# A change to a kernel

A Trainium2 kernel in raw Bass. Each change is traced through the code before it is run; then its result is given, and at the end why.

## The inputs

From the reference program:

~~~python
D_MODEL = 1024
BATCH = 1
SEQ = 256
DEPTH = 2
D_RNN = D_MODEL
N_LRU_BLOCKS = 8
LRU_BLOCK = D_RNN // N_LRU_BLOCKS
CONV_WIDTH = 4
CONV_PAD_LEFT = 1
LRU_C = 8.0
HEAD_DIM = 64
HEADS_PER_GROUP = 4
WINDOWS = (128, 512, 2048)
DILATIONS = (1, 4, 16)
N_GROUPS = len(WINDOWS)
N_ATT_HEADS = N_GROUPS * HEADS_PER_GROUP
ATT_WIDTH = N_ATT_HEADS * HEAD_DIM
ATT_OUT = HEADS_PER_GROUP * HEAD_DIM
ROT_DIM = HEAD_DIM // 4
ROPE_THETA = 500000.0
BAND_BLOCK = 64
N_BRANCHES = 2
IN_WIDTH = 2 * D_RNN + 3 * ATT_WIDTH + N_BRANCHES * D_MODEL
D_FF = 2816
N_EXPERTS = 8
TOP_K = 2
D_EXPERT = 3584
N_DENSE = (DEPTH + 1) // 2
N_MOE = DEPTH // 2
RMS_EPS = 1e-6
kernel_name = "hybrid_rglru_dilated_attn_moe_encoder"
_drawn_inputs = setup_inputs
def setup_inputs(seed: int = 0) -> dict:
    key = jax.random.key(seed)
    ks = jax.random.split(key, 24)
    f32 = jnp.float32
    def nrm(k, shape, fan_in):
        return jax.random.normal(k, shape, f32) * (fan_in ** -0.5)
    u = jax.random.uniform(ks[10], (DEPTH, 2, D_RNN), f32, 0.9, 0.999)
    a0 = u ** (1.0 / LRU_C)
    lru_lambda = jnp.log(a0) - jnp.log1p(-a0)
    return {
        "x": jax.random.normal(ks[0], (BATCH, SEQ, D_MODEL), f32),
        "norm_mix_g": 1.0 + 0.02 * jax.random.normal(ks[1], (DEPTH, D_MODEL), f32),
        "w_in": nrm(ks[2], (DEPTH, D_MODEL, IN_WIDTH), D_MODEL),
        "conv_w": nrm(ks[3], (DEPTH, CONV_WIDTH, D_RNN), CONV_WIDTH),
        "conv_b": 0.02 * jax.random.normal(ks[4], (DEPTH, D_RNN), f32),
        "w_rgate": nrm(ks[5], (DEPTH, 2, N_LRU_BLOCKS, LRU_BLOCK, LRU_BLOCK), LRU_BLOCK),
        "b_rgate": 0.02 * jax.random.normal(ks[6], (DEPTH, 2, D_RNN), f32),
        "w_igate": nrm(ks[7], (DEPTH, 2, N_LRU_BLOCKS, LRU_BLOCK, LRU_BLOCK), LRU_BLOCK),
        "b_igate": 0.02 * jax.random.normal(ks[8], (DEPTH, 2, D_RNN), f32),
        "lru_lambda": lru_lambda,
        "w_proj_lru": nrm(ks[11], (DEPTH, D_RNN, D_MODEL), D_RNN),
        "w_proj_att": nrm(ks[12], (DEPTH, ATT_OUT, D_MODEL), ATT_OUT),
        "w_out": nrm(ks[13], (DEPTH, D_MODEL, D_MODEL), D_MODEL),
        "norm_ffn_g": 1.0 + 0.02 * jax.random.normal(ks[14], (DEPTH, D_MODEL), f32),
        "w_dense_gate": nrm(ks[15], (N_DENSE, D_MODEL, D_FF), D_MODEL),
        "w_dense_up": nrm(ks[16], (N_DENSE, D_MODEL, D_FF), D_MODEL),
        "w_dense_down": nrm(ks[17], (N_DENSE, D_FF, D_MODEL), D_FF),
        "w_router": nrm(ks[18], (N_MOE, D_MODEL, N_EXPERTS), D_MODEL),
        "w_exp_gate": nrm(ks[19], (N_MOE, N_EXPERTS, D_MODEL, D_EXPERT), D_MODEL),
        "w_exp_up": nrm(ks[20], (N_MOE, N_EXPERTS, D_MODEL, D_EXPERT), D_MODEL),
        "w_exp_down": nrm(ks[21], (N_MOE, N_EXPERTS, D_EXPERT, D_MODEL), D_EXPERT),
        "final_norm_g": 1.0 + 0.02 * jax.random.normal(ks[22], (D_MODEL,), f32),
    }
def setup_inputs(seed=0):
    import zlib
    import numpy as np
    out = dict(_drawn_inputs(seed))
    spreads = {}
    factors = {'b_rgate': 3.326, 'b_igate': 2.945, 'final_norm_g': 2.824}
    for name, (base, spread) in spreads.items():
        noise = np.random.default_rng([zlib.crc32(name.encode()), seed]).standard_normal(out[name].shape)
        drawn = base * np.exp(spread * noise) if base else spread * noise
        out[name] = __import__('jax').numpy.asarray(drawn.astype(out[name].dtype))
    for name, factor in factors.items():
        out[name] = (out[name] * factor).astype(out[name].dtype)
    return out
~~~

## The kernel

This version passes the check below. Parts that the changes do not touch are left out, as marked.

~~~python
from collections import deque
from contextlib import ExitStack
import numpy as np
import concourse.bass as bass
from concourse import mybir
F32 = mybir.dt.float32
F32R = mybir.dt.float32r
I32 = mybir.dt.int32
ALU = mybir.AluOpType
ACT = mybir.ActivationFunctionType
AX = mybir.AxisListType
P = 128
D = 1024
KT = D // P
T = 256
TB = T // P
DEPTH = 2
CB = 512
HEADS, SLOTS, GROUPS, DH = 12, 4, 3, 64
QK = 2 * HEADS * DH
VW = HEADS * DH
# ... lines 22 to 26 left out
F_DENSE, F_EXP, EXPERTS = 2816, 3584, 8
# ... lines 28 to 41 left out
DSTEPS = F_DENSE // CB
STRIP = 32
GROUPS_E = 3
CAP = STRIP * GROUPS_E
LANES = P // STRIP
UNITS_E = 2
LANE_W = F_EXP // (UNITS_E * LANES)
UNIT_W = LANES * LANE_W
UNIT_TILES = LANE_W // STRIP
UNIT_PARTS = 2 * KT
def dense_order():
    out = []
    for c in range(DSTEPS + 1):
        kind, parts = ("n", 2) if c < DSTEPS else ("h", 1)
        step = [((w, c), kind, i) for w in ("gate", "up") for i in range(parts)]
        out += sorted(step, key=lambda part: part[2]) if c == 0 else step
# ... lines 58 to 65 stand in the diff
N_IN = E_ORDER.index(("down", 0))
N_DOWN = E_PARTS - N_IN
AT_COMBINE = [2, 2, 4, 4]
WHOLE = N_DOWN // 4 * 4
HID_TURNS = TB * (P // STRIP) ** 2
PUT_OFF = 3
E_TURNS = 4
# ... lines 73 to 79 stand in the diff
def schedule():
    steps = []
# ... lines 82 to 130 left out
        for gap, gate in ((24.5, ("g1", 0)), (25, ("g1", 1)), (25.5, ("g0", 0)), (26, ("g0", 1))):
# ... lines 132 to 139 left out
        for g, (name, _, i) in enumerate(MIXER):
# ... lines 141 to 187 left out
    half_at, last_half, pair, freed, kinds = {}, {}, {}, {}, {}
# ... lines 189 to 208 left out
    turn, n = {}, 0
# ... lines 210 to 219 left out
HALF_AT, LAST_HALF, PAIR, FREED, KIND, TURN, N_TURN, N_HALF, HIGHS = tables()
# ... lines 221 to 226 left out
    place, value = [], []
# ... lines 228 to 247 left out
def build(nc, stream, e_in, e_down, gates_w, x_in, norms, consts_in, vecs_in, out, tokens, table):
    with ExitStack() as ctx:
        def keep(name, shape, dt=F32, into=ctx):
            return into.enter_context(nc.sbuf_tensor(name, shape, dt))
        def sem(name):
            return ctx.enter_context(nc.semaphore(name))
# ... lines 254 to 310 left out
        with ExitStack() as m:
# ... lines 312 to 322 left out
            yt = keep("yt", [P, CB], into=m)
# ... lines 324 to 326 left out
            index = keep("index", [P, 1], I32, m)
# ... lines 328 to 343 left out
            most_i = keep("most_i", [P, 2], I32, m)
            code = keep("code", [P, 4, TB, EXPERTS - 1], into=m)
# ... lines 346 to 351 stand in the diff
        sT = xn[:, :, :].rearrange("p b d -> p (b d)")[:, 0:4 * N_DOWN * STRIP].rearrange(
            "p (s d t) -> p s d t", s=4, d=N_DOWN)
        early = [bank[0][:, :], bank[1][:, :], bank[2][:, :]]
        late = [bank[3][:, :], mid[:, 0, :], mid[:, 1, :]]
# ... lines 356 to 358 left out
        high_0, high_1, low_0, low_1 = (spare[:, n, :] for n in range(4))
        iota = const[:, C_IOTA:C_IOTA + P]
        before = const[:, C_BEFORE:C_BEFORE + P]
# ... lines 362 to 391 left out
        used = sem("halves_used")
# ... lines 393 to 437 left out
        e_silu = sem("expert_silu")
        hid_turned = sem("hidden_turned_by_vector")
        hid_low = sem("hidden_remainder")
        e_hid = sem("expert_hidden")
        hT_turned = sem("hidden_turned")
        number_s = sem("token_numbers")
        rows_turned = sem("selection_turned")
# ... lines 445 to 450 stand in the diff
        index_ready = sem("row_numbers_ready")
        stored = sem("tokens_stored")
        rows_landed = sem("expert_rows_landed")
        g_turned = sem("expert_rows_turned")
# ... lines 455 to 457 left out
        g_ready = sem("gathered")
# ... lines 459 to 463 left out
        row_act = sem("output_rows_scalar_steps")
        row_dve = sem("output_rows_vector_steps")
# ... lines 466 to 529 left out
        U0 = N_HALF
        E_LAST = EXPERTS * E_PARTS
# ... lines 532 to 545 left out
        def is_last(pas, e):
            return pas == 0 and type(e) is int and e == EXPERTS - 1
# ... lines 548 to 551 left out
        def seven(pas, e):
            return pas == 0 and not is_last(pas, e)
        def gT_of(pas, e):
            return gTs[e % 2] if pas == 0 else gTs[0]
        def weights_of(pas, i, e):
            if pas:
                return raw[:, i % SLOW, :]
            if e or i >= R:
                return place_of(PLACE[e * E_PARTS + i])
            return raw[:, PLACE[i], :]
        def place_of(p):
            return extra[:, :] if p == WIDE else wide[:, p, :]
# ... lines 564 to 569 stand in the diff
                eng.wait_ge(landed[PLACE[m]], LANDED_AT[m])
            else:
                p = i % SLOW
                eng.wait_ge(landed[p], 16 * (LOADS[p] + (pas - 1) * E_LAST // SLOW + i // SLOW + 1)
                            + e * (16 * E_PARTS // SLOW))
# ... lines 575 to 580 left out
        def _(sp):
# ... lines 582 to 638 left out
        def _(pool):
# ... lines 640 to 666 left out
            def fetch(n, e):
                pool.wait_ge(index_ready, n + 1 + e)
                nc.gpsimd.indirect_dma_start(fetched[0:CAP, :], None, tokens,
                                             bass.IndirectOffsetOnAxis(ap=index[0:CAP, 0:1], axis=0)).then_inc(rows_landed, 16)
            for e in range(EXPERTS - 1):
# ... lines 672 to 683 stand in the diff
            pool.wait_ge(pick_ready, 2 * TB)
            for k in range(2):
# ... lines 686 to 708 left out
        def _(act):
# ... lines 710 to 914 left out
            def experts(pas):
                u0 = U0 + pas * E_LAST
                y0 = outputs_from(pas)
                q0 = pas * EXPERTS * UNITS_E
                def gathered():
                    if pas:
                        act.wait_ge(g_turned, TURNED_G * FETCHES[pas])
                    for j in range(2):
                        act.wait_ge(g_full, 2 * pas + j + 1)
                        nc.scalar.activation(gTs[0][:, 4 * j:4 * j + 4, :],
                                             late[1 + j][:, 0:4 * CAP].rearrange("p (k t) -> p k t", k=4),
                                             ACT.Copy).then_inc(g_ready, 1)
                def output(e):
                    act.wait_ge(y_blank, 2)
                    act.wait_ge(used, u0 + e * E_PARTS)
                    nc.scalar.activation(y_hi[0:CAP, xslice(0)], turn[0][0:CAP, :], ACT.Copy).then_inc(y_act, 1)
                    nc.scalar.activation(yt[0:2 * STRIP, :], turn[1][2 * STRIP:P, :], ACT.Copy).then_inc(y_act, 1)
                    nc.scalar.activation(yt[2 * STRIP:CAP, :], turn[0][CAP:P, :], ACT.Copy).then_inc(y_act, 1)
                    act.wait_ge(y_dve, 3 * y0 + 2 + e * 3)
                    act.wait_ge(y_act, 4 * y0 + 3 + e * 4)
                    nc.scalar.activation(y_hi[0:CAP, xslice(1)], yt[0:CAP, :], ACT.Copy).then_inc(y_act, 1)
# ... lines 936 to 953 stand in the diff
                gathered()
                for e in each_expert(act, pas):
                    if is_last(pas, e):
# ... lines 957 to 959 left out
                        output(e)
# ... lines 961 to 972 stand in the diff
            def last_quarter():
                act.wait_ge(gained, 2)
                act.wait_ge(rstd_ready, 2 * DEPTH + 2)
                nc.scalar.activation(xn[:, 1, xslice(1)], picked[:, 0, xslice(1)], ACT.Copy,
# ... lines 977 to 1009 left out
        def _(pe):
# ... lines 1011 to 1254 left out
            def strip(s_):
                return slice(STRIP * s_, STRIP * (s_ + 1))
            def experts(pas):
# ... lines 1258 to 1270 left out
                for e in each_expert(pe, pas):
                    put_off = []
                    owed_0, owed_1 = deque(), deque()
                    gT = gT_of(pas, e)
                    for i, (what, *which) in enumerate(E_ORDER):
# ... lines 1276 to 1284 left out
                        w_ = weights_of(pas, i, e)
                        if what == "in":
                            u, kt, m = which
                            if u == 0 and kt == 0:
                                pe.wait_ge(g_ready, 2 * pas + 1 + m)
# ... lines 1290 to 1303 stand in the diff
                            if i == N_IN and pas:
                                pe.wait_ge(summed, 4 * y0 + 4 + e * 4)
                            elif i == N_IN and e:
                                pe.wait_ge(row_act, ROW_ACT * e)
                                pe.wait_ge(row_dve, ROW_DVE * e)
                            d = which[0]
                            for u in range(UNITS_E):
                                if d == u * UNIT_TILES // 2:
                                    pe.wait_ge(hT_turned, GROUPS_E * (q0 + u + 1) + e * (GROUPS_E * UNITS_E))
                            first, last = i == N_IN, i == E_PARTS - 1
                            if seven(pas, e):
# ... lines 1315 to 1322 stand in the diff
                                                                for c in range(2))
                                owed_0.extend([(a31, b11), (a32, b21)])
# ... lines 1325 to 1354 stand in the diff
                                continue
                            h_ = hT[:, 2 * d:2 * d + 2, :].rearrange("p c t -> p (c t)")
                            for c in range(2):
                                n0, n1 = (w_[:, c * D + n * CB:c * D + (n + 1) * CB] for n in range(2))
# ... lines 1359 to 1395 left out
        def _(dve):
# ... lines 1397 to 1788 left out
            def experts(pas):
# ... lines 1790 to 1829 left out
                def add_picked():
                    for k in range(2):
                        for b in range(TB):
                            dve.wait_ge(pick_landed[2 * b + k], 16)
                            if k:
                                dve.wait_ge(picked_added, b + 1)
                            nc.vector.scalar_tensor_tensor(
                                out=x[:, b, :], in0=picked[:, 2 * b + k, :], scalar=pick[:, 2 + k, b:b + 1],
                                in1=x[:, b, :], op0=ALU.mult, op1=ALU.add).then_inc(picked_added, 1)
                c0 = ROUNDS[pas]
                def turn_fetched(e):
                    dve.wait_ge(rows_landed, 16 * (FETCHES[pas] + 1) + e * 16)
                    gT = gT_of(pas, e + 1)
                    for t_ in range(GROUPS_E):
                        own_ = fetched[STRIP * t_:STRIP * (t_ + 1), :].rearrange("p (k f) -> p k f", f=P)
                        for z in range(P // STRIP):
# ... lines 1846 to 1878 stand in the diff
                        for r in range(P // STRIP):
                            lanes = slice(STRIP * r, STRIP * (r + 1))
                            nc.vector.transpose(
                                rows[STRIP * j:STRIP * (j + 1), :].rearrange("p (b t) -> p b t", b=TB)[:, :, lanes],
                                sel[lanes, :, STRIP * j:STRIP * (j + 1)]).then_inc(rows_turned, 1)
                if pas:
                    dve.wait_ge(index_ready, FETCHES[pas])
                    select(slice(1, 2))
                turn_selection(c0 + 1, 0)
                dve.wait_ge(number_s, TB)
# ... lines 1889 to 1906 stand in the diff
                                                ALU.add).then_inc(row_dve, 1)
                        dve.wait_ge(row_stored, 16 * e)
                        dve.wait_ge(row_act, before_a + 11)
                        dve.wait_ge(row_dve, before_d + 3)
                        nc.vector.tensor_tensor(y_rows[0:CAP, xslice(0)], yt[0:CAP, :], low_1[0:CAP, :],
                                                ALU.add).then_inc(row_dve, 1)
                        dve.wait_ge(row_act, before_a + 12)
                        dve.wait_ge(row_dve, before_d + 4)
                        nc.vector.tensor_tensor(y_rows[0:CAP, xslice(1)], high_0[0:CAP, :], high_1[0:CAP, :],
                                                ALU.add).then_inc(row_dve, 1)
                    elif pas:
                        output(e)
                        for m in range(4):
                            add_output(t0 + m + 1 + e * E_TURNS, m // 2, m % 2, turn[m % 2][:, :],
                                       column(e))
                    dve.wait_ge(rows_turned, TURNED_G * (c0 + 1) + e * TURNED_G)
                    dve.wait_ge(selT_ready, 3)
                    nc.vector.tensor_copy(selT[0:CAP, :], rows[0:CAP, :]).then_inc(selT_ready, 1)
                    if not is_last(pas, e):
# ... lines 1926 to 1929 left out
                        dve.wait_ge(rows_turned, TURNED_G * (c0 + 2) + e * TURNED_G)
# ... lines 1931 to 1936 left out
                        nc.vector.tensor_scalar(index[0:CAP, :], row_sum[0:CAP, :], -1.0, 0.0, ALU.add,
# ... lines 1938 to 1966 stand in the diff
            def ends(pas):
                y0, te = outputs_from(pas), turns_from(pas) + EXPERTS * E_TURNS
                last = slice(EXPERTS, EXPERTS + 1)
# ... lines 1970 to 1972 left out
                else:
                    dve.wait_ge(used, U0 + (pas + 1) * E_LAST)
# ... lines 1975 to 1977 left out
                half = yt[0:2 * STRIP, :]
# ... lines 1979 to 1983 left out
            def last_norm():
                dve.wait_ge(s_gain, 16 * 2 * DEPTH)
                def mean(b):
                    one = slice(b, b + 1)
# ... lines 1988 to 1990 left out
                def inverse(b):
                    one = slice(b, b + 1)
# ... lines 1993 to 2029 left out
    kt = {"n": 4, "h": 8, "w": 2}[kind]
    return pack_cols(w[i * kt * P:(i + 1) * kt * P], kt, w.shape[1]).reshape(P, PART)
def weight_stream(inp):
# ... lines 2033 to 2038 left out
    g0 = 2 * D + 3 * VW
    for L in range(DEPTH):
        w_in = inp["w_in"][L]
        for (what, i), kind, part in MIXER:
# ... lines 2043 to 2069 left out
                put(w, kind, part)
    assert n == STATIC_PARTS
# ... lines 2072 to 2078 stand in the diff
            np.ascontiguousarray(down).reshape(EXPERTS * N_DOWN, P, PART))
def token_order():
    return np.arange(T).reshape(T // RES, RES).transpose().reshape(T)
# ... lines 2082 to 2114 left out
    gates = np.stack([inp["w_rgate"], inp["w_igate"]], axis=2)
    gates = gates.transpose(0, 4, 1, 2, 3, 5).reshape(DEPTH, P, -1)
# ... lines 2117 to 2133 left out
~~~

## The check

Each version is built for the chip and then run in the instruction-level simulator with its race detector on. The run must end, and the outputs must be finite and agree with the reference within bounds. A version can fail by a data race, a semaphore race, a deadlock, NaN or inf, wrong values, a read of memory that it has not written, or a refusal by the build. The simulator fills memory that was never written with NaN and refuses most reads of bytes that still belong to an earlier tile. The race detector takes semaphore waits and drains, with what follows from them, as order. Queue order serves between TensorE's matmuls and transposes, except in the row-tile case below; on another engine it does not order a compute instruction's write after an earlier compute instruction's read, whatever the distance. It also counts as data races, when nothing orders them, two engines on one PSUM bank and 32-partition quadrant, reads included; two matmuls from different row tiles of one tiling mode into one bank and quadrant; and two Pool instructions in which different Q7 cores both read or both write the same 16 partitions, the cores being counted from each operand's start partition. A wait on an engine's compute instruction covers its earlier compute instructions. Most reads of SBUF or PSUM bytes last written under another tensor's name are refused, padding included.

## Change 1, to the kernel above

~~~diff
--- before.py
+++ after.py
@@ -58,8 +58,12 @@
         if c:
             out += [(("down", c - 1, n), "n", 0) for n in range(2)]
     return out[:-1] + [(("down", DSTEPS, 0), "s", 0)] + out[-1:]
+IN_ORDER = ((0, 0), (0, 1), (1, 0), (0, 2), (1, 1), (0, 3), (1, 2), (1, 3))
+GATE_PARTS = 2 * (IN_ORDER.index((0, KT // 2 - 1)) + 1)
+SIDE = LANE_W // 2
+PAIRS_E = UNITS_E * KT // 2
 def expert_order():
-    out = [("in", u, kt + k, m) for u in range(UNITS_E) for kt in range(0, KT, 2) for m in range(2) for k in range(2)]
+    out = [("in", u, 2 * p + k, m) for u in range(UNITS_E) for m, p in IN_ORDER for k in range(2)]
     return out + [("down", d) for d in range(UNITS_E * UNIT_TILES // 2)]
 E_ORDER = expert_order()
 E_PARTS = len(E_ORDER)
@@ -73,7 +77,11 @@
 TURNED_G = GROUPS_E * (P // STRIP)
 SLOW = 2
 SETS = 4
-AHEAD = 3
+AHEAD = 4
+SLOTS_E = 2 * PAIRS_E + N_DOWN
+PAIR_AT = [E_ORDER.index(("in", u, kt, 0)) for u in range(UNITS_E) for kt in range(0, KT, 2)]
+DOWN_AT = [N_IN + d for d in range(N_DOWN)]
+assert SLOTS_E % 2 == 0
 ROW_ACT = 12
 ROW_DVE = 6
 BY_GROUP = (2, 0, 1)
@@ -346,6 +354,8 @@
             pick = keep("pick", [P, 4, TB], into=m)
             pick_i = keep("pick_i", [P, 2, TB], I32, m)
             y_rows = keep("y_rows", [P, D], into=m)
+            part_sum = keep("part_sum", [P, 4, SIDE], into=m)
+            gS = keep("gS", [P, 4, KT // 2, STRIP], into=m)
         bank = [ctx.enter_context(nc.psum_tensor(f"bank{i}", [P, CB], F32)) for i in range(4)]
         mid = ctx.enter_context(nc.psum_tensor("mid", [P, 2, CB], F32))
         turn = [ctx.enter_context(nc.psum_tensor(f"turn{i}", [P, CB], F32)) for i in range(2)]
@@ -445,6 +455,9 @@
         h_sums = sem("hidden_sums")
         w_first = sem("weight_sums_first_pair")
         w_second = sem("weight_sums_third")
+        x_sums = sem("gathered_sums")
+        gate_copied = sem("gate_products_copied")
+        gate_sums = sem("gate_sums_steps")
         w_sums = sem("weight_sums_ready")
         w_sums_used = sem("weight_sums_used")
         index_s = sem("row_number_steps")
@@ -564,6 +577,24 @@
         def set_of(n):
             n = n % SETS
             return (sums_a, sums_w)[n // (SETS // 2)][:, n % (SETS // 2), :, :]
+        def gate_sets(n):
+            return [set_of(m)[:, j:j + 2, :].rearrange("p j f -> p (j f)")[:, 0:LANES * SIDE].rearrange(
+                "p (r f) -> p r f", r=LANES) for m in (n, n + 1) for j in (0, 2)]
+        def slot_of(e, i):
+            what, *which = E_ORDER[i]
+            if what == "down":
+                return e * SLOTS_E + 2 * PAIRS_E + which[0]
+            return e * SLOTS_E + which[0] * KT + which[1]
+        def gate_banks(pas, e):
+            if not seven(pas, e):
+                return late if is_last(pas, e) else early
+            return (late[0], late[1], early[0], early[1], late[2]) if e % 2 else (turn[0], turn[1], *early)
+        def up_banks(pas, e):
+            if not seven(pas, e):
+                return early if is_last(pas, e) else late
+            return (turn[0], turn[1], early[2]) if e % 2 else late
+        def down_banks(e):
+            return late if e % 2 else (turn[0], turn[1], early[2])
         def part_landed(eng, pas, i, e):
             if pas == 0:
                 m = e * E_PARTS + i
@@ -672,12 +703,6 @@
                 if e:
                     pool.wait_ge(g_turned, TURNED_G * e)
                 fetch(FETCHES[0], e)
-                for d in range(N_DOWN):
-                    n = e * N_DOWN + d
-                    own_ = set_of(n)
-                    pool.wait_ge(w_second, n + 1)
-                    nc.gpsimd.tensor_tensor(own_[:, 3, :], weights_of(0, N_IN + d, e)[:, 2 * CB:3 * CB], own_[:, 2, :],
-                                            ALU.subtract).then_inc(w_sums, 1)
                 pool.wait_ge(row_dve, ROW_DVE * (e + 1))
                 pool.dma_start(table[1 + e * CAP:1 + (e + 1) * CAP, :], y_rows[0:CAP, :]).then_inc(row_stored, 16)
             pool.wait_ge(row_stored, 16 * EXPERTS)
@@ -936,18 +961,19 @@
                 def output_rows(e):
                     def piece(dst, src):
                         nc.scalar.activation(dst, src, ACT.Copy).then_inc(row_act, 1)
+                    b0, b1, b2 = down_banks(e - 1)
                     act.wait_ge(used, u0 + e * E_PARTS)
                     act.wait_ge(selT_ready, 3)
-                    piece(yt[64:96, :], late[2][0:32, :])
-                    piece(low_1[64:96, :], late[2][96:128, :])
-                    piece(high_1[64:96, :], late[2][32:64, :])
-                    piece(high_1[0:32, :], turn[0][96:128, :])
-                    piece(yt[0:64, :], turn[1][0:64, :])
-                    piece(high_0[0:32, :], turn[0][64:96, :])
-                    piece(high_0[64:96, :], turn[1][96:128, :])
-                    piece(high_0[32:64, :], turn[1][32:64, :])
-                    piece(low_0[0:32, :], turn[1][64:96, :])
-                    piece(low_0[32:64, :], turn[1][64:96, :])
+                    piece(yt[64:96, :], b2[0:32, :])
+                    piece(low_1[64:96, :], b2[96:128, :])
+                    piece(high_1[64:96, :], b2[32:64, :])
+                    piece(high_1[0:32, :], b0[96:128, :])
+                    piece(yt[0:64, :], b1[0:64, :])
+                    piece(high_0[0:32, :], b0[64:96, :])
+                    piece(high_0[64:96, :], b1[96:128, :])
+                    piece(high_0[32:64, :], b1[32:64, :])
+                    piece(low_0[0:32, :], b1[64:96, :])
+                    piece(low_0[32:64, :], b1[64:96, :])
                     act.wait_ge(row_dve, ROW_DVE * (e - 1) + 2)
                     piece(low_1[32:64, :], high_1[0:32, :])
                     piece(high_1[32:64, :], high_1[0:32, :])
@@ -961,12 +987,24 @@
                     elif e:
                         output_rows(e)
                     for u in range(UNITS_E):
-                        act.wait_ge(used, u0 + (u + 1) * UNIT_PARTS - 2 + e * E_PARTS)
+                        gates = gate_banks(pas, e)
+                        act.wait_ge(used, u0 + u * UNIT_PARTS + GATE_PARTS + e * E_PARTS)
+                        if seven(pas, e):
+                            k = e * UNITS_E + u
+                            if k:
+                                act.wait_ge(gate_sums, 5 * k)
+                            nc.scalar.activation(part_sum[:, 0, :], gates[2][:, 0:SIDE], ACT.Copy).then_inc(gate_copied, 1)
+                            nc.scalar.activation(part_sum[:, 1, :], gates[1][:, SIDE:LANE_W],
+                                                 ACT.Copy).then_inc(gate_copied, 1)
                         for n_, t_ in enumerate(BY_GROUP):
                             if not is_first(pas, e) or u:
                                 act.wait_ge(hT_turned, GROUPS_E * (q0 + u - 1) + n_ + 1 + e * (GROUPS_E * UNITS_E))
-                            nc.scalar.activation(eh[t_][:, :], early[t_][:, 0:LANE_W],
-                                                 ACT.Silu).then_inc(e_silu, 1)
+                            gate = gates[t_][:, 0:LANE_W]
+                            if seven(pas, e):
+                                if t_ < 2:
+                                    act.wait_ge(gate_sums, 5 * k + 4 + t_)
+                                gate = gates[4][:, 0:LANE_W] if t_ == 2 else eh[t_][:, :]
+                            nc.scalar.activation(eh[t_][:, :], gate, ACT.Silu).then_inc(e_silu, 1)
             def last_deviation(b):
                 act.wait_ge(ms_ready, 2 * DEPTH + b + 1)
                 nc.scalar.activation(sd[:, b:b + 1], ms[:, b:b + 1], ACT.Sqrt).then_inc(sd_ready, 1)
@@ -1290,14 +1328,52 @@
                             if i == 0:
                                 if not is_first(pas, e):
                                     pe.wait_ge(g_turned, TURNED_G * FETCHES[pas] + e * TURNED_G)
+                            if m == 0 and seven(pas, e):
+                                if kt == 0 and u:
+                                    pe.wait_ge(gate_sums, 5 * (e * UNITS_E + u))
+                                    pe.wait_ge(e_silu, GROUPS_E * (e * UNITS_E + u - 1) + 1)
+                                elif kt == 0 and e:
+                                    pe.wait_ge(e_hid, GROUPS_E * e * UNITS_E)
+                                g0, g1, g2, g3, g4 = gate_banks(pas, e)
+                                def four(place, h_, moving, opens=True, closes=True):
+                                    for r in range(LANES):
+                                        ins = nc.tensor.matmul(place[strip(r), :], h_, moving[:, r, :],
+                                                               start=opens and kt < 2, stop=closes and kt >= KT - 2)
+                                    return ins
+                                own_ = w_.rearrange("p (r f) -> p r f", r=LANES)
+                                first_side, second_side = own_[:, :, 0:SIDE], own_[:, :, SIDE:LANE_W]
+                                at0, at1 = slice(0, SIDE), slice(SIDE, LANE_W)
+                                a1, a2, a3 = (gT[:, kt, strip(t_)] for t_ in range(GROUPS_E))
+                                if kt % 2 == 0:
+                                    four(g2[:, at0], a1, first_side, closes=False)
+                                    four(g4[:, 0:LANE_W], a3, own_, closes=False)
+                                    continue
+                                n = slot_of(e, i - 1)
+                                t1, t3, t2, t4 = gate_sets(n)
+                                s1, s2, s3, s4 = (gS[:, j, kt // 2, :] for j in range(4))
+                                four(g0[:, at0], a1, first_side, closes=False)
+                                if kt == 1:
+                                    pe.wait_ge(x_sums, 4 * (e + 1))
+                                four(g2[:, at1], s4, second_side, opens=False)
+                                pe.wait_ge(w_second, n + 2)
+                                four(g3[:, at0], s3, t3)
+                                four(g1[:, at1], s1, t1, closes=False)
+                                four(g0[:, at1], s2, t2, opens=False).then_inc(used, 1)
+                                pe.wait_ge(w_sums, n + 2)
+                                four(g1[:, at0], a2, t4, opens=False).then_inc(w_sums_used, 2)
+                                four(g4[:, 0:LANE_W], a3, own_, opens=False).then_inc(used, 1)
+                                continue
                             if kt == 0 and not (is_first(pas, e) and u == 0):
                                 pe.wait_ge((e_silu, e_hid)[m], GROUPS_E * (q0 + u) + e * (GROUPS_E * UNITS_E))
+                            if kt == 0 and u == 0 and m == 0 and is_last(pas, e):
+                                pe.wait_ge(e_hid, GROUPS_E * e * UNITS_E)
                             if kt == 0 and u == 0 and m == 1 and pas == 0 and e:
-                                pe.wait_ge(row_act, ROW_ACT * (e - 1) + 3)
-                                pe.wait_ge(row_dve, ROW_DVE * (e - 1) + 1)
+                                pe.wait_ge(row_act, ROW_ACT * (e - 1) + (10 if seven(pas, e) else 3))
+                                pe.wait_ge(row_dve, ROW_DVE * (e - 1) + (3 if seven(pas, e) else 1))
+                            place = (gate_banks(pas, e), up_banks(pas, e))[m]
                             for t_ in range(GROUPS_E):
                                 for r in range(LANES):
-                                    ins = nc.tensor.matmul((early, late)[m][t_][strip(r), 0:LANE_W], gT[:, kt, strip(t_)],
+                                    ins = nc.tensor.matmul(place[t_][strip(r), 0:LANE_W], gT[:, kt, strip(t_)],
                                                            w_[:, r * LANE_W:(r + 1) * LANE_W],
                                                            start=kt == 0, stop=kt == KT - 1)
                         else:
@@ -1315,8 +1391,13 @@
                                 for u in range(UNITS_E):
                                     if d == u * UNIT_TILES // 2:
                                         pe.wait_ge(h_sums, 4 * (q0 + u + 1) + e * (4 * UNITS_E))
-                                pe.wait_ge(w_second, e * N_DOWN + d + 1)
-                                t1, t3, t2, t4 = (set_of(e * N_DOWN + d)[:, j, :] for j in range(4))
+                                if d == 0:
+                                    pe.wait_ge(gate_sums, 5 * (e + 1) * UNITS_E)
+                                    pe.wait_ge(e_silu, GROUPS_E * ((e + 1) * UNITS_E - 1) + 1)
+                                b0, b1, b2 = down_banks(e)
+                                n = slot_of(e, i)
+                                pe.wait_ge(w_second, n + 1)
+                                t1, t3, t2, t4 = (set_of(n)[:, j, :] for j in range(4))
                                 s1, s2, s3, s4 = (sT[:, j, d, :] for j in range(4))
                                 b11, b12, b21, b22 = (w_[:, j * CB:(j + 1) * CB] for j in range(4))
                                 a11, a12, a21, a22, a31, a32 = (hT[:, 2 * d + c, strip(t_)] for t_ in range(GROUPS_E)
@@ -1325,30 +1406,28 @@
                                 owed_1.extend([(a31, b12), (a32, b22)])
                                 def term(bank_, lane, h_, b_, from_=0, to=N_DOWN - 1):
                                     return nc.tensor.matmul(bank_[strip(lane), :], h_, b_, start=d == from_, stop=d == to)
-                                term(turn[0], 0, a11, b11)
-                                term(turn[1], 1, s3, t3)
-                                term(turn[1], 2, s1, t1)
-                                term(turn[0], 3, s2, t2)
-                                term(turn[1], 0, a12, b21)
+                                term(b0, 0, a11, b11)
+                                term(b1, 1, s3, t3)
+                                term(b1, 2, s1, t1)
+                                term(b0, 3, s2, t2)
+                                term(b1, 0, a12, b21)
                                 if d % 4 or d >= WHOLE:
-                                    if d == 1:
-                                        pe.wait_ge(e_hid, GROUPS_E * (q0 + UNITS_E - 1) + 1 + e * (GROUPS_E * UNITS_E))
-                                    term(late[2], 1, *owed_1.popleft(), 1)
-                                    term(turn[0], 2, s4, b22)
-                                    term(turn[1], 3, *owed_1.popleft())
-                                    term(late[2], 0, *owed_0.popleft(), 1)
-                                    pe.wait_ge(w_sums, e * N_DOWN + d + 1)
-                                    term(turn[0], 1, a22, t4).then_inc(w_sums_used, 1)
-                                    ins = term(late[2], 2, *owed_0.popleft(), 1)
+                                    term(b2, 1, *owed_1.popleft(), 1)
+                                    term(b0, 2, s4, b22)
+                                    term(b1, 3, *owed_1.popleft())
+                                    term(b2, 0, *owed_0.popleft(), 1)
+                                    pe.wait_ge(w_sums, n + 1)
+                                    term(b0, 1, a22, t4).then_inc(w_sums_used, 1)
+                                    ins = term(b2, 2, *owed_0.popleft(), 1)
                                     if d % 4 == 1 and d < WHOLE:
-                                        ins = nc.tensor.matmul(turn[1][strip(3), :], *owed_1.popleft(), start=False, stop=False)
+                                        ins = nc.tensor.matmul(b1[strip(3), :], *owed_1.popleft(), start=False, stop=False)
                                     elif d < WHOLE:
-                                        ins = term(late[2], 3, *owed_0.popleft(), 2, WHOLE - 1)
+                                        ins = term(b2, 3, *owed_0.popleft(), 2, WHOLE - 1)
                                 else:
-                                    pe.wait_ge(w_sums, e * N_DOWN + d + 1)
-                                    term(turn[0], 1, a22, t4).then_inc(w_sums_used, 1)
-                                    term(turn[0], 2, s4, b22)
-                                    ins = term(turn[1], 3, *owed_1.popleft())
+                                    pe.wait_ge(w_sums, n + 1)
+                                    term(b0, 1, a22, t4).then_inc(w_sums_used, 1)
+                                    term(b0, 2, s4, b22)
+                                    ins = term(b1, 3, *owed_1.popleft())
                                 ended = (0, 1, 1, 2)[d % 4] if d < WHOLE else 1
                                 if ended:
                                     ins.then_inc(used, ended)
@@ -1846,33 +1925,114 @@
                             lanes = slice(STRIP * z, STRIP * (z + 1))
                             nc.vector.transpose(gT[lanes, :, STRIP * t_:STRIP * (t_ + 1)],
                                                 own_[:, :, lanes]).then_inc(g_turned, 1)
-                def hidden_sums(e, u):
-                    n = 4 * (q0 + u + e * UNITS_E)
-                    own_ = hT[:, u * UNIT_TILES:(u + 1) * UNIT_TILES, :].rearrange("p (d c) t -> p d c t", c=2)
+                def strip_sums(own_, place, ready, n):
                     a11, a12 = (own_[:, :, c, 0:STRIP] for c in range(2))
                     a21, a22 = (own_[:, :, c, STRIP:2 * STRIP] for c in range(2))
+                    s1, s2, s3, s4 = place
+                    nc.vector.tensor_tensor(s1, a21, a22, ALU.add).then_inc(ready, 1)
+                    nc.vector.tensor_tensor(s3, a11, a21, ALU.subtract).then_inc(ready, 1)
+                    dve.wait_ge(ready, n + 1)
+                    nc.vector.tensor_tensor(s2, s1, a11, ALU.subtract).then_inc(ready, 1)
+                    dve.wait_ge(ready, n + 3)
+                    nc.vector.tensor_tensor(s4, a12, s2, ALU.subtract).then_inc(ready, 1)
+                def hidden_sums(e, u):
                     half = UNIT_TILES // 2
-                    s1, s2, s3, s4 = (sT[:, j, u * half:(u + 1) * half, :] for j in range(4))
-                    nc.vector.tensor_tensor(s1, a21, a22, ALU.add).then_inc(h_sums, 1)
-                    nc.vector.tensor_tensor(s3, a11, a21, ALU.subtract).then_inc(h_sums, 1)
-                    dve.wait_ge(h_sums, n + 1)
-                    nc.vector.tensor_tensor(s2, s1, a11, ALU.subtract).then_inc(h_sums, 1)
-                    dve.wait_ge(h_sums, n + 3)
-                    nc.vector.tensor_tensor(s4, a12, s2, ALU.subtract).then_inc(h_sums, 1)
+                    strip_sums(hT[:, u * UNIT_TILES:(u + 1) * UNIT_TILES, :].rearrange("p (d c) t -> p d c t", c=2),
+                               [sT[:, j, u * half:(u + 1) * half, :] for j in range(4)],
+                               h_sums, 4 * (q0 + u + e * UNITS_E))
+                def gathered_sums(e):
+                    if e == 0:
+                        dve.wait_ge(g_ready, 2)
+                    else:
+                        dve.wait_ge(g_turned, TURNED_G * e)
+                        dve.wait_ge(w_sums_used, (e - 1) * SLOTS_E + 2 * PAIRS_E)
+                    strip_sums(gT_of(pas, e)[:, :, :].rearrange("p (d c) t -> p d c t", c=2),
+                               [gS[:, j, :, :] for j in range(4)], x_sums, 4 * e)
+                def combine_gate(e, u):
+                    k = e * UNITS_E + u
+                    g0, g1, g2, g3, _ = gate_banks(pas, e)
+                    p1, p5, b_, c_ = (part_sum[:, j, :] for j in range(4))
+                    low, high = eh[0], eh[1]
+                    def pair(a):
+                        return a.rearrange("p (n c) -> p n c", n=2)
+                    def twice(a):
+                        return a.rearrange("p (o c) -> p o c", o=1).to_broadcast([P, 2, SIDE])
+                    dve.wait_ge(gate_copied, 2 * (k + 1))
+                    if k:
+                        dve.wait_ge(hT_turned, GROUPS_E * k)
+                    nc.vector.tensor_tensor(pair(low[:, :]), pair(g0[:, 0:LANE_W]), twice(p1), ALU.add).then_inc(gate_sums, 1)
+                    nc.vector.tensor_tensor(c_, g2[:, SIDE:LANE_W], p5, ALU.add).then_inc(gate_sums, 1)
+                    dve.wait_ge(gate_sums, 5 * k + 1)
+                    nc.vector.tensor_tensor(b_, g3[:, 0:SIDE], low[:, SIDE:LANE_W], ALU.add).then_inc(gate_sums, 1)
+                    dve.wait_ge(gate_sums, 5 * k + 2)
+                    nc.vector.tensor_tensor(low[:, SIDE:LANE_W], low[:, SIDE:LANE_W], c_, ALU.add).then_inc(gate_sums, 1)
+                    dve.wait_ge(gate_sums, 5 * k + 3)
+                    nc.vector.tensor_tensor(pair(high[:, :]), pair(g1[:, 0:LANE_W]), twice(b_), ALU.add).then_inc(gate_sums, 1)
+                def gating(e, u):
+                    done_ = GROUPS_E * (q0 + u)
+                    step_e = GROUPS_E * UNITS_E
+                    ups = up_banks(pas, e)
+                    dve.wait_ge(used, U0 + pas * E_LAST + (u + 1) * UNIT_PARTS + e * E_PARTS)
+                    for n_, t_ in enumerate(BY_GROUP):
+                        dve.wait_ge(e_silu, done_ + n_ + 1 + e * step_e)
+                        nc.vector.tensor_tensor(eh[t_][:, :], ups[t_][:, 0:LANE_W], eh[t_][:, :],
+                                                ALU.mult).then_inc(e_hid, 1)
+                    for n_, t_ in enumerate(BY_GROUP):
+                        dve.wait_ge(e_hid, done_ + n_ + 1 + e * step_e)
+                        nc.vector.transpose(
+                            hT[:, u * UNIT_TILES:(u + 1) * UNIT_TILES, STRIP * t_:STRIP * (t_ + 1)],
+                            eh[t_][:, :].rearrange("p (k f) -> p k f", f=STRIP)).then_inc(hT_turned, 1)
+                    if seven(pas, e):
+                        dve.wait_ge(hT_turned, done_ + GROUPS_E + e * step_e)
+                        hidden_sums(e, u)
                 def weight_sums(e, parts):
-                    for d in parts:
-                        n = e * N_DOWN + d
-                        own_ = set_of(n)
-                        w_ = weights_of(pas, N_IN + d, e)
-                        blocks = w_.rearrange("p (c n f) -> p c n f", c=2, n=2)
-                        part_landed(dve, pas, N_IN + d, e)
-                        if n >= SETS:
-                            dve.wait_ge(w_sums_used, n - SETS + 1)
-                        nc.vector.tensor_tensor(own_[:, 0:2, :], blocks[:, :, 1, :], blocks[:, 0, :, :],
-                                                ALU.subtract).then_inc(w_first, 1)
-                        dve.wait_ge(w_first, n + 1)
-                        nc.vector.tensor_tensor(own_[:, 2, :], own_[:, 1, :], w_[:, 0:CB],
-                                                ALU.add).then_inc(w_second, 1)
+                    def first_sums(i):
+                        n = slot_of(e, i)
+                        if E_ORDER[i][0] == "in":
+                            t1, t3, _, _ = gate_sets(n)
+                            if n >= SETS:
+                                dve.wait_ge(w_sums_used, n - SETS + 2)
+                            for j, t_ in enumerate((t1, t3)):
+                                own_ = weights_of(pas, i + j, e).rearrange("p (r f) -> p r f", r=LANES)
+                                part_landed(dve, pas, i + j, e)
+                                nc.vector.tensor_tensor(t_, own_[:, :, SIDE:LANE_W], own_[:, :, 0:SIDE],
+                                                        ALU.subtract).then_inc(w_first, 1)
+                        else:
+                            blocks = weights_of(pas, i, e).rearrange("p (c n f) -> p c n f", c=2, n=2)
+                            part_landed(dve, pas, i, e)
+                            if n >= SETS:
+                                dve.wait_ge(w_sums_used, n - SETS + 1)
+                            nc.vector.tensor_tensor(set_of(n)[:, 0:2, :], blocks[:, :, 1, :], blocks[:, 0, :, :],
+                                                    ALU.subtract).then_inc(w_first, 1)
+                    def third_sum(i):
+                        n = slot_of(e, i)
+                        w_ = weights_of(pas, i, e)
+                        if E_ORDER[i][0] == "in":
+                            _, t3, t2, _ = gate_sets(n)
+                            dve.wait_ge(w_first, n + 2)
+                            nc.vector.tensor_tensor(t2, t3, w_.rearrange("p (r f) -> p r f", r=LANES)[:, :, 0:SIDE],
+                                                    ALU.add).then_inc(w_second, 2)
+                        else:
+                            dve.wait_ge(w_first, n + 1)
+                            nc.vector.tensor_tensor(set_of(n)[:, 2, :], set_of(n)[:, 1, :], w_[:, 0:CB],
+                                                    ALU.add).then_inc(w_second, 1)
+                    def last_sum(i):
+                        n = slot_of(e, i)
+                        if E_ORDER[i][0] == "in":
+                            _, _, t2, t4 = gate_sets(n)
+                            own_ = weights_of(pas, i + 1, e).rearrange("p (r f) -> p r f", r=LANES)
+                            dve.wait_ge(w_second, n + 2)
+                            nc.vector.tensor_tensor(t4, own_[:, :, 0:SIDE], t2, ALU.subtract).then_inc(w_sums, 2)
+                        else:
+                            dve.wait_ge(w_second, n + 1)
+                            nc.vector.tensor_tensor(set_of(n)[:, 3, :], weights_of(pas, i, e)[:, 2 * CB:3 * CB],
+                                                    set_of(n)[:, 2, :], ALU.subtract).then_inc(w_sums, 1)
+                    for at_, i in enumerate(parts):
+                        first_sums(i)
+                        if at_:
+                            last_sum(parts[at_ - 1])
+                        third_sum(i)
+                    last_sum(parts[-1])
                 def turn_selection(n, e):
                     dve.wait_ge(sel_ready, TB * n + e * TB)
                     for j in range(GROUPS_E):
@@ -1889,18 +2049,24 @@
                 for e in each_expert(dve, pas):
                     if is_last(pas, e):
                         most_reg.append(dve.value_load(most_i[0:1, 0:1], min_val=0, max_val=T))
+                    if seven(pas, e):
+                        if e == 0:
+                            weight_sums(e, PAIR_AT[0:1])
+                            gathered_sums(e)
+                        weight_sums(e, PAIR_AT[1:2])
                     if pas == 0 and e:
+                        b0, b1, b2 = down_banks(e - 1)
                         before_a, before_d = ROW_ACT * (e - 1), ROW_DVE * (e - 1)
                         one = slice(0, STRIP)
                         third = slice(2 * STRIP, 3 * STRIP)
                         dve.wait_ge(row_act, before_a + 1)
-                        nc.vector.tensor_tensor(yt[third, :], late[2][third, :], yt[third, :],
+                        nc.vector.tensor_tensor(yt[third, :], b2[third, :], yt[third, :],
                                                 ALU.add).then_inc(row_dve, 1)
                         dve.wait_ge(row_act, before_a + 4)
-                        nc.vector.tensor_tensor(high_1[one, :], turn[0][one, :], high_1[one, :],
+                        nc.vector.tensor_tensor(high_1[one, :], b0[one, :], high_1[one, :],
                                                 ALU.add).then_inc(row_dve, 1)
                         dve.wait_ge(row_act, before_a + 5)
-                        nc.vector.tensor_tensor(yt[0:2 * STRIP, :], turn[0][0:2 * STRIP, :], yt[0:2 * STRIP, :],
+                        nc.vector.tensor_tensor(yt[0:2 * STRIP, :], b0[0:2 * STRIP, :], yt[0:2 * STRIP, :],
                                                 ALU.add).then_inc(row_dve, 1)
                         dve.wait_ge(row_act, before_a + 10)
                         nc.vector.tensor_tensor(high_0[0:CAP, :], high_0[0:CAP, :], low_0[0:CAP, :],
@@ -1938,29 +2104,27 @@
                                                 ALU.max).then_inc(index_ready, 1)
                     if is_first(pas, e):
                         find_picks()
-                    for u in range(UNITS_E):
-                        if is_last(pas, e) and u == UNITS_E - 1:
-                            add_picked()
-                        done_ = GROUPS_E * (q0 + u)
-                        step_e = GROUPS_E * UNITS_E
-                        dve.wait_ge(used, U0 + pas * E_LAST + (u + 1) * UNIT_PARTS + e * E_PARTS)
-                        for n_, t_ in enumerate(BY_GROUP):
-                            dve.wait_ge(e_silu, done_ + n_ + 1 + e * step_e)
-                            nc.vector.tensor_tensor(eh[t_][:, :], late[t_][:, 0:LANE_W], eh[t_][:, :],
-                                                    ALU.mult).then_inc(e_hid, 1)
-                        for n_, t_ in enumerate(BY_GROUP):
-                            dve.wait_ge(e_hid, done_ + n_ + 1 + e * step_e)
-                            nc.vector.transpose(
-                                hT[:, u * UNIT_TILES:(u + 1) * UNIT_TILES, STRIP * t_:STRIP * (t_ + 1)],
-                                eh[t_][:, :].rearrange("p (k f) -> p k f", f=STRIP)).then_inc(hT_turned, 1)
-                        if seven(pas, e):
-                            dve.wait_ge(hT_turned, done_ + GROUPS_E + e * step_e)
-                            hidden_sums(e, u)
-                            if u == 0:
-                                turn_fetched(e)
-                                weight_sums(e, range(AHEAD))
-                            else:
-                                weight_sums(e, range(AHEAD, N_DOWN))
+                    if seven(pas, e):
+                        weight_sums(e, PAIR_AT[2:4])
+                        combine_gate(e, 0)
+                        weight_sums(e, PAIR_AT[4:6])
+                        gating(e, 0)
+                        weight_sums(e, PAIR_AT[6:7])
+                        turn_fetched(e)
+                        weight_sums(e, PAIR_AT[7:8])
+                        combine_gate(e, 1)
+                        weight_sums(e, DOWN_AT[0:AHEAD])
+                        gating(e, 1)
+                        if seven(pas, e + 1):
+                            gathered_sums(e + 1)
+                        weight_sums(e, DOWN_AT[AHEAD:])
+                        if seven(pas, e + 1):
+                            weight_sums(e + 1, PAIR_AT[0:1])
+                    else:
+                        for u in range(UNITS_E):
+                            if is_last(pas, e) and u == UNITS_E - 1:
+                                add_picked()
+                            gating(e, u)
                     if pas and not is_last(pas, e):
                         dve.wait_ge(used, U0 + pas * E_LAST + N_IN + e * E_PARTS)
                         turn_fetched(e)
@@ -2072,7 +2236,8 @@
     return out
 def expert_weights(inp):
     both = np.stack([inp["w_exp_gate"][0], inp["w_exp_up"][0]], axis=1)
-    both = both.reshape(EXPERTS, 2, KT // 2, 2, P, UNITS_E, UNIT_W).transpose(0, 5, 2, 1, 3, 4, 6)
+    both = both.reshape(EXPERTS, 2, KT // 2, 2, P, UNITS_E, UNIT_W).transpose(0, 5, 1, 2, 3, 4, 6)
+    both = np.stack([both[:, :, m, p] for m, p in IN_ORDER], axis=2)
     down = inp["w_exp_down"][0].reshape(EXPERTS, UNITS_E, LANES, UNIT_TILES, STRIP, D).transpose(0, 1, 3, 2, 4, 5)
     down = down.reshape(EXPERTS, N_DOWN, 2, P, D).transpose(0, 1, 3, 2, 4)
     return (np.ascontiguousarray(both).reshape(EXPERTS * N_IN, P, UNIT_W),
~~~

### Trace

1. The diff in order. Order hunk: `IN_ORDER`, `GATE_PARTS`=2*(index of (0,3)=5, +1)=12, `SIDE`=LANE_W//2, `PAIRS_E`. Constants: `AHEAD` 3→4, `SLOTS_E`, `PAIR_AT`, `DOWN_AT`. Buffers `part_sum`, `gS`. Semaphores `x_sums`, `gate_copied`, `gate_sums`. Helpers `gate_sets`, `slot_of`, `gate_banks`, `up_banks`, `down_banks`. Pool loses the fourth weight sum. Scalar: `output_rows` uses `down_banks(e-1)`; gate copies and Silu. PE: seven-product gate and renamed down banks. Vector: `strip_sums`, `gathered_sums`, `combine_gate`, `gating`, `weight_sums`, row additions, main loop. Host: weight packing.

2. Sizes. LANE_W = 3584/(2·4) = 448, SIDE = 224, UNIT_W = 1792, UNIT_TILES = 14, N_DOWN = 14, N_IN = 32, E_PARTS = 46, PAIRS_E = 8, SLOTS_E = 16+14 = 30. A set is 4×512; `[:, j:j+2]` flattened is 1024, cut to 4·224 = 896. `part_sum` costs 4·224·4 = 3584 bytes, `gS` 4·4·32·4 = 2048 bytes: 5632 bytes per partition. The total cannot be formed from the printed lines.

3. Stream order against host. `expert_order` gives (u, m, p, k). Host: after the transpose the axes are (E, U, m, p, k, P, W); `both[:, :, m, p]` yields (E, U, k, P, W), stacked at axis 2 gives (E, U, 8, k, P, W). This matches. Gate pairs p=0,1,2,3 sit at unit positions 0,2,6,10; up pairs at 4,8,12,14. `GATE_PARTS`=12 is right.

4. `PAIR_AT` = [0,2,6,10,16,18,22,26]. `slot_of(e, i)` = e·30 + u·8 + kt: even slots 0,2,...,14, then 16..29 for down. Sets of a pair n, n+1 with n even: n%4 is 0 or 2, both in one buffer. `gate_sets` order is (n: j0), (n: j2), (n+1: j0), (n+1: j2); unpacked in Vector as t1, t3, t2, t4 and in PE as `t1, t3, t2, t4`. Consistent. e·30 is even, so parity holds for odd experts.

5. Algebra. Split A rows: a11 = strip 0 of even kt, a12 strip 0 of odd kt; a21, a22 strip 1. B11 = even-part first side, B12 = even-part second side, B21, B22 of the odd part. t1 = B12−B11 from part i; t3 = B22−B21... the down form has t3 = second of c=1 minus first of c=1, = B22−B12 or B22−B21? `blocks` are (c, n): c=1 gives B22−B21 with `own_[:,1]`, then t2 = t3 + B11 and t4 = b21 − t2 (`[2CB:3CB]`). The pair form: t3 + first side of part i, then first side of part i+1 minus t2. The same form.

6. Products: P1 = a11·B11, P2 = a12·B21, P3 = s1·t1, P4 = s2·t2, P5 = s3·t3, P6 = s4·B22, P7 = a22·t4. With s1=a21+a22, s2=s1−a11, s3=a11−a21, s4=a12−s2. Expected (transposed-sign Winograd): C11=P1+P2; U2=P1+P4; U3=U2+P5; C21=U3+P7 up to sign; C22=U3+P3; C12=U2+P3+P6. Check t2 = B22−B21+B11, t1 = B12−B11, t3 = B22−B21: standard uses T1=B12−B11, T2=B22−T1, T3=B22−B12. Here B's naming: the standard with T3=B22−B12, T2 = B22−B12+B11 and T4 = T2−B21. So is B12 the second side of the even part? With t3 from part i+1's sides, t3 = B22−B21, different from B22−B12.

7. Test by coefficient. C22 = a21·B12+a22·B22. U3+P3 = a11B11 + (a21+a22−a11)(B22−B21+B11) + (a11−a21)(B22−B21) + (a21+a22)(B12−B11) = a22(B22−B21) + a21·B11+a22·B11 ... collecting: a11: B11−(B22−B21+B11)+(B22−B21)=0. a21: (B22−B21+B11)−(B22−B21)+B12−B11 = B12. a22: B22−B21+B11+B12−B11 = B22−B21+B12. This would be wrong by a22(B12−B21) if the naming is as read. So what does the passing down code mean by its blocks? It has b11,b12,b21,b22 as w_[j·CB] with c=j//2, so b11=(c0,n0), b12=(c0,n1), b21=(c1,n0), b22=(c1,n1). `blocks[:, :, 1, :] − blocks[:, 0, :, :]` must be re-read: the second operand indexes c=0 and keeps n. So the entries are (c0,n1)−(c0,n0)=B12−B11 and (c1,n1)−(c0,n1)=B22−B12. The down form is then standard: t3 = B22−B12.8. Apply that to the gate. `first_sums` runs `for j, t_ in enumerate((t1, t3))` with `own_ = weights_of(pas, i + j, e)...` and writes `own_[:, :, SIDE:LANE_W] - own_[:, :, 0:SIDE]`. For j=0, B12−B11. For j=1 the view is part i+1 (odd kt), so t3 = B22−B21, not B22−B12. This corrects step 5: the two forms are not the same. t2 becomes B22−B21+B11 and t4 = B21−t2.

9. Do the products or the combination compensate? PE: g2 at0 = a11·B11, g0 at0 = a12·B21, g2 at1 = s4·B22, g3 = s3·t3, g1 at1 = s1·t1, g0 at1 = s2·t2, g1 at0 = a22·t4. `combine_gate`: `low` = [P1+P2, P1+P4], `b_` = P5+U2 = U3, `c_` = P6+P3, `low` second side += c_, `high` = [P7+U3, P3+U3]. Then C21 = a21·B11 + a22·(t2+t4) = a21·B11+a22·B21, correct. C22 = a21·B12 + a22·(B22−B21+B12), wrong by a22(B12−B21). C12 = a12·B22 + a11·B11 + s2(B11−B21) + s1(B12−B11) = a12·B22 + a11·B21 + s1(B12−B21), instead of a11·B12 + a12·B22. The second side of the gate for token strips 0 and 1 is wrong by whole-sized terms, since B12 and B21 are independent random blocks. Nothing cancels this.

10. Accumulation bits. The Trainium skill's PSUM page says `first_mm` clears the bits of a whole bank × quadrant. g0: at0 opens at kt=1, at1 has `opens=False`. g1: at1 opens, at0 does not. g2: at0 opens at kt=0, at1 does not. g3, g4 have one group each. No partial sum is cleared.

11. Set reuse and deadlock, e=0. Vector fills slots 0 and 2 freely. Slot 4 waits `w_sums_used` ≥ 2, slot 6 ≥ 4; PE provides these after `x_sums` ≥ 4, already given by `gathered_sums(0)`. `combine_gate(0)` waits `gate_copied` 2, after `used` 12. Slot 8 ≥ 6 and slot 10 ≥ 8 come from unit 0. Slot 12 ≥ 10 needs unit 1's first pair: PE waits `gate_sums` 5 and `e_silu` 1, both earlier. Slot 16 waits 13, met at 14; slot 19 waits 16, all pairs. For e=1, slot 32 waits 30, all of expert 0. No circle appears.

12. Banks. Even experts: gate in turn0, turn1 and early, up in late, down in turn0, turn1, early2. Odd: gate in late and early0/1, up in turn/early2, down in late. Gate of e=1 over late waits `e_hid` 6, after expert 0's up reads. Up of e=1 over turn/early2 waits `row_act` 10 and `row_dve` 3, after the copies and three Vector reads of expert 0's output. Down over gate banks waits `gate_sums` 10(e+1) and the group-2 Silu. Expert 7: gate in late waits `e_hid` 42; up in early2 waits pieces 1 to 3 and `row_dve` 1. These close.

13. `part_sum`: Scalar rewrites slots 0 and 1 after `gate_sums` 5k, when all reads have finished. `combine_gate` writes `eh` after `hT_turned` 3k; Scalar applies Silu to eh[0] at 5k+4 and to eh[1] at 5k+5, after the respective final additions. `gS` rewrite waits `w_sums_used` of all previous pairs; the later s-products of each pair precede t4's matmul on TensorE, in order. The first users of turn0/1 before expert 0 are on left-out lines.

14. Forecast: the ordering traced holds, while t3 is taken from the wrong pair of blocks for seven of eight experts on every schedule. The values stay finite, and a tolerance cannot absorb an error of the product's own size, so the run should end with wrong values.

Verdict before the run: it gives wrong values (chance of passing: 3 in 100).

### Result

The version was refused by the build.

~~~text
AssertionError: matmul output free dimension mismatch: expected 512 (rhs free dimension), but got 448
  line 1047, in build: @block.tensor
  line 1469, in _: experts(0)
  line 1349, in experts: four(g4[:, 0:LANE_W], a3, own_, closes=False)
  line 1340, in four: ins = nc.tensor.matmul(place[strip(r), :], h_, moving[:, r, :],
~~~

## Trying a fix

The message stops `four(g4[:, 0:LANE_W], a3, own_, closes=False)`: the output has 448 = LANE_W columns, the moving operand 512. The down code slices a weight place up to 4 * CB = 2048 columns, while a gate part fills UNIT_W = 4 * 448 = 1792. The change's `w_.rearrange("p (r f) -> p r f", r=LANES)` divides 2048 by 4, so lanes start every 512 columns instead of 448. SIDE slices hid that in the preceding call. Every lane view must be cut to UNIT_W first; widening the output would multiply wrong columns. The same slip stands in `first_sums`, `third_sum` and `last_sum`. Separately, step 9's fault holds: t3 must be second side of part i + 1 minus second side of part i, as in the down form, so its subtrahend is mended too.

~~~diff
--- before.py
+++ after.py
@@ -1341,5 +1341,5 @@
                                                                start=opens and kt < 2, stop=closes and kt >= KT - 2)
                                     return ins
-                                own_ = w_.rearrange("p (r f) -> p r f", r=LANES)
+                                own_ = w_[:, 0:UNIT_W].rearrange("p (r f) -> p r f", r=LANES)
                                 first_side, second_side = own_[:, :, 0:SIDE], own_[:, :, SIDE:LANE_W]
                                 at0, at1 = slice(0, SIDE), slice(SIDE, LANE_W)
@@ -1993,8 +1993,9 @@
                             if n >= SETS:
                                 dve.wait_ge(w_sums_used, n - SETS + 2)
+                            from_ = weights_of(pas, i, e)[:, 0:UNIT_W].rearrange("p (r f) -> p r f", r=LANES)
                             for j, t_ in enumerate((t1, t3)):
-                                own_ = weights_of(pas, i + j, e).rearrange("p (r f) -> p r f", r=LANES)
+                                own_ = weights_of(pas, i + j, e)[:, 0:UNIT_W].rearrange("p (r f) -> p r f", r=LANES)
                                 part_landed(dve, pas, i + j, e)
-                                nc.vector.tensor_tensor(t_, own_[:, :, SIDE:LANE_W], own_[:, :, 0:SIDE],
+                                nc.vector.tensor_tensor(t_, own_[:, :, SIDE:LANE_W], from_[:, :, j * SIDE:(j + 1) * SIDE],
                                                         ALU.subtract).then_inc(w_first, 1)
                         else:
@@ -2011,5 +2012,5 @@
                             _, t3, t2, _ = gate_sets(n)
                             dve.wait_ge(w_first, n + 2)
-                            nc.vector.tensor_tensor(t2, t3, w_.rearrange("p (r f) -> p r f", r=LANES)[:, :, 0:SIDE],
+                            nc.vector.tensor_tensor(t2, t3, w_[:, 0:UNIT_W].rearrange("p (r f) -> p r f", r=LANES)[:, :, 0:SIDE],
                                                     ALU.add).then_inc(w_second, 2)
                         else:
@@ -2021,5 +2022,5 @@
                         if E_ORDER[i][0] == "in":
                             _, _, t2, t4 = gate_sets(n)
-                            own_ = weights_of(pas, i + 1, e).rearrange("p (r f) -> p r f", r=LANES)
+                            own_ = weights_of(pas, i + 1, e)[:, 0:UNIT_W].rearrange("p (r f) -> p r f", r=LANES)
                             dve.wait_ge(w_second, n + 2)
                             nc.vector.tensor_tensor(t4, own_[:, :, 0:SIDE], t2, ALU.subtract).then_inc(w_sums, 2)
~~~

All lane views become 4 by 448, so g4's shapes agree and Vector reads the columns the host packed. With t3 = B22 − B12 the four outputs reduce to the plain products. The added read of part i ends before `w_second` and hence before its `used`, so no count changes. The build stopped early, so the broadcast views in `combine_gate` and orders over left-out lines remain untested; these leave moderate risk. Chance of passing: 72 in 100.

The patched version passed the check.

The pass confirms that the cut views and the new subtrahend of t3, together, build and give values within bounds with no race reported; the patched version was not run on a chip. It cures both faults, adds no wait and gives up no part of the change. The cuts on Vector and the t3 hunk were not run alone, so the share of each in the values is not proven.

## Why change 1 failed

The message states the deciding rule for a matmul without `perf_mode=DoubleRow`: its output free size must equal that of its moving operand. Before the change the lanes were sliced as `w_[:, r * LANE_W:(r + 1) * LANE_W]`, which does not depend on the slot's width.

The second fault has its own rule: a seven-product form holds only if each sum joins the blocks that its algebra names, and t3 joins one block from each part of the pair. A view of one part cannot supply a difference between two parts.

On a chip. The build refuses this version, so no program exists and nothing reaches a chip.

The trace in hindsight. Step 8 quoted `weights_of(pas, i + j, e)...` with the rearrange elided, and steps 5, 6, 8 and 9 took the sides as halves of a 448-column lane. Step 2 had UNIT_W = 1792 but set it against no slot width.

The algebra of steps 8 and 9 holds as a second fault, which the patched version mends by subtracting the second side of part i. That fault's effect alone was not run. Step 5 called the pair form and the down form the same, which step 8 had already corrected. Step 14 forecast wrong values, but the build stops first.

To carry over. When a change replaces explicit column slices of a shared buffer by a `rearrange` that fixes only the number of groups, divide the buffer's full width by that number and compare the quotient with the group width that the replaced slices used. Do this for every reader of the view, since readers that slice it further can agree in size and still take the wrong columns.
